# Two-layer trunk of gated dual attention and convolutional feed-forward blocks

A Trainium2 kernel in Tile, and a series of changes to it. Each change is traced through the code, then its result is given.

The kernel runs two layers over 512 tokens of width 1024, kept transposed with features on partitions. Weights stream through the `raw` ring on the sync queue; the operands of the projections are split into a rounded F32R part and a remainder, and many of these projections use a seven-product scheme in `strassen`. Each layer computes stick-breaking attention (`sb_pair`), three groups of softmax attention (`dil_unit`) combined through `ml` and `ex`, gated mixing, and a feed-forward block with a three-tap convolution. TensorE accumulates in the PSUM pools `pa` and `pt`, while ScalarE, VectorE and GpSimd do the elementwise work. Tile derives all semaphores from tile accesses, and tags with fixed buffer counts decide when a tile may take a slot.

## The inputs

The reference program's inputs, by name, type and shape:

~~~text
x: float32 [1, 512, 1024]
positions: int32 [1, 512]
norm_mix: float32 [2, 1024]
w_in: float32 [2, 1024, 5120]
b_gate: float32 [2, 2048]
w_proj_a: float32 [2, 256, 1024]
w_proj_b: float32 [2, 256, 1024]
w_out: float32 [2, 1024, 1024]
norm_ffn: float32 [2, 1024]
w_up: float32 [2, 1024, 5632]
conv_w: float32 [2, 3, 2816]
conv_b: float32 [2, 2816]
w_down: float32 [2, 2816, 1024]
norm_final: float32 [1024]
~~~

## The kernel

This version passes the check below.

~~~python
import math
from contextlib import ExitStack, nullcontext
import numpy as np
import concourse.bass as bass
import concourse.tile as tile
from concourse import mybir
from concourse._compat import with_exitstack
F32 = mybir.dt.float32
F32R = mybir.dt.float32r
BF16 = mybir.dt.bfloat16
I32 = mybir.dt.int32
AF = mybir.ActivationFunctionType
ALU = mybir.AluOpType
AX = mybir.AxisListType
PSUM = bass.MemoryType.PSUM
L = 2
T = 512
D = 1024
KD = 8
FF = 2816
MF = 22
EPS = 1e-5
NEG = -1e30
GROUPS = (4, 4, 4, 4, 3, 3)
ND = 4
V_PAIRS = ((11, 6), (7, 8))
NRING = 12
NG = 12
NVT = 8
NB = 32
NRAW = 5
H = (slice(0, 256), slice(256, 512))
LNEXP = "natural_log_exp_and_others"
MIX_ORDER = (("gate", 0), ("gate", 1), ("gate", 2), ("gate", 3), ("p", 1), ("p", 2), ("p", 0), ("p", 3))
CONVS = {0: (0, 1, 2, 3), 1: (4, 5)}
RB_K = 5
SS_M, RB_M = 1, 7
NV = 120
MAGIC = 12582912.0
PI_LO = 3.1415925
C_ID, C_M0, C_M2, C_TRI, C_STR, C_INV, C_SGN = 0, 128, 384, 512, 640, 768, 769
C_N = 770
SHUF = [i + 8 if i % 16 < 8 else i - 8 for i in range(32)]
def ffn_order():
    out, prev, g0 = [], None, 0
    for n in GROUPS:
        for i in range(n):
            out.append(("up", g0, n, g0 + i))
            if prev:
                out += [("dn", *prev, c) for c in range(4 * i // n, 4 * (i + 1) // n)]
        prev, g0 = (g0, n), g0 + n
    return out + [("dn", *prev, c) for c in range(2)]
def weight_plan():
    plan = []
    c256 = lambda c: [(256 * c, 256 * c + 256)]
    v = [("in", range(KD), c256(a) + c256(b)) for a, b in V_PAIRS]
    plan.append(v[0])
    for c in (9, 10):
        plan.append(("in", range(KD), c256(c)))
    plan.append(v[1])
    for c in (0, 3, 1, 4, 2, 5):
        plan.append(("in", range(KD), c256(c)))
    for what, mp in MIX_ORDER:
        if what == "gate":
            plan.append(("in", range(KD), c256(12 + mp)))
            plan.append(("in", range(KD), c256(16 + mp)))
        else:
            plan.append(("p", range(4), c256(mp)))
    for c in range(4):
        plan.append(("out", range(KD), c256(c)))
    for what, g0, n, c in ffn_order():
        if what == "up":
            plan.append(("up", range(KD), [(128 * c, 128 * c + 128), (FF + 128 * c, FF + 128 * c + 128)]))
        elif g0 + n < MF:
            plan.append(("dn", range(g0, g0 + n), c256(c)))
        else:
            plan.append(("dn", range(g0, g0 + n), [(512 * c, 512 * c + 512)]))
    return plan
def plan_cols(p):
    return len(p[1]) * sum(b - a for a, b in p[2])
def shape_constants():
    c = np.zeros((128, C_N), np.float32)
    p = np.arange(128)[:, None]
    f = np.arange(128)[None, :]
    c[:, C_ID:C_ID + 128] = p == f
    c[:, C_M0:C_M0 + 128] = np.where(f >= p, 0.0, NEG)
    c[:, C_M0 + 128:C_M0 + 256] = np.where(f <= p, 0.0, NEG)
    c[:, C_M2:C_M2 + 128] = np.where((f <= p) & (p % 4 == f % 4), 0.0, NEG)
    c[:, C_TRI:C_TRI + 128] = np.where(p >= f, -1.0, 0.0)
    c[:, C_STR:C_STR + 128] = np.where(p < f, 0.0, NEG)
    inv = [float.fromhex(h) for h in ("0x1.0p+0", "0x1.8d275ep-3", "0x1.34119p-5", "0x1.ddee9cp-8",
                                      "0x1.72ba44p-10", "0x1.1f91fp-12", "0x1.be2188p-15", "0x1.5a0f4ep-17")]
    for r in range(128):
        c[r, C_INV] = inv[r % 8]
        c[r, C_SGN] = -1.0 if r % 16 < 8 else 1.0
    return c
@with_exitstack
def trunk(ctx: ExitStack, tc: tile.TileContext, xt_d, pos_d, cst_d, vec_d, w_d, out_d):
    nc = tc.nc
    V, S, G, PE = nc.vector, nc.scalar, nc.gpsimd, nc.tensor
    one = ctx.enter_context(tc.tile_pool(name="one", bufs=1))
    wp = ctx.enter_context(tc.tile_pool(name="wp", bufs=3))
    sp = ctx.enter_context(tc.tile_pool(name="sp", bufs=1))
    tp = ctx.enter_context(tc.tile_pool(name="tp", bufs=2))
    dp = ctx.enter_context(tc.tile_pool(name="dp", bufs=1, space=bass.MemoryType.DRAM))
    pa = ctx.enter_context(tc.tile_pool(name="pa", bufs=4, space=PSUM))
    pt = ctx.enter_context(tc.tile_pool(name="pt", bufs=4, space=PSUM))
    cnt = [0]
    def nm(s):
        cnt[0] += 1
        return f"{s}_{cnt[0]}"
    def slot(name, dt=F32):
        return sp.tile([128, 512], dt, tag="g", name=nm(name), bufs=NG)
    def vslot(name, dt=F32):
        return sp.tile([128, 512], dt, tag="v", name=nm(name), bufs=NVT)
    def vslot_r(name):
        return vslot(name, F32R)
    def bslot(name, dt=F32):
        return sp.tile([128, 512], dt, tag="b", name=nm(name), bufs=NB)
    def bslot_r(name):
        return bslot(name, F32R)
    def scratch(name, dt=F32):
        return temp(name, dt, bufs=4, tag="S")
    def temp(name, dt=F32, bufs=None, shape=(128, 512), tag=None):
        return tp.tile(list(shape), dt, tag=tag or name, name=nm(name), bufs=bufs)
    def acc():
        return pa.tile([128, 512], F32, tag="acc", name=nm("acc"))
    def att(name):
        return pt.tile([128, 512], F32, tag="att", name=nm(name))
    cst = one.tile([128, C_N], F32, name="cst")
    vec = one.tile([128, L * NV + 8], F32, name="vec")
    nc.scalar.dma_start(vec, vec_d)
    pre = S.preload_act_table_set(LNEXP)
    x_dram = dp.tile([128, KD, T], F32, name="x_dram")
    def x_tiles():
        return [sp.tile([128, 2, T], F32, tag="x", name=nm("x"), bufs=4) for _ in range(4)]
    xp = x_tiles()
    x = [xp[k // 2][:, k % 2] for k in range(KD)]
    nc.sync.dma_start(xp[0][:, 0], xt_d[:, 0])
    ident = cst[:, C_ID:C_ID + 128]
    ones = one.tile([128, 128], F32, name="ones")
    V.memset(ones, 1.0)
    eps_t = one.tile([128, 1], F32, name="eps_t")
    V.memset(eps_t, EPS)
    half_pi = one.tile([128, 1], F32, name="half_pi")
    V.memset(half_pi, math.pi / 2)
    Ct = one.tile([128, T], F32, name="Ct")
    St = one.tile([128, T], F32, name="St")
    def rope_tables(after):
        pf = temp("pf", tag="s1")
        V.tensor_copy(pf[0:1], pos[0:1])
        ps = att("pos")
        PE.matmul(ps, ones[0:1], pf[0:1], start=True, stop=True)
        ang = temp("t1", tag="s1")
        V.tensor_scalar(ang, ps, cst[:, C_INV:C_INV + 1], None, op0=ALU.mult)
        kf = temp("t2", tag="ss")
        V.tensor_scalar(kf, ang, 1.0 / (2 * math.pi), MAGIC, op0=ALU.mult, op1=ALU.add)
        V.tensor_scalar(kf, kf, -MAGIC, None, op0=ALU.add)
        c1 = 6.28125
        c2 = float(np.float32(np.round((2 * math.pi - c1) * 2.0 ** 20) / 2.0 ** 20))
        c3 = 2 * math.pi - c1 - c2
        for c in (c1, c2, c3):
            V.scalar_tensor_tensor(ang, kf, -c, ang, op0=ALU.mult, op1=ALU.add)
        V.tensor_scalar(ang, ang, PI_LO, -PI_LO, op0=ALU.min, op1=ALU.max)
        ab = temp("t3", tag="ss")
        with tc.issue_after(after):
            S.activation(ab, ang, AF.Abs)
        S.activation(St, ang, AF.Sin)
        last = S.activation(Ct, ab, AF.Sin, bias=half_pi, scale=-1.0)
        V.tensor_scalar(St, St, cst[:, C_SGN:C_SGN + 1], None, op0=ALU.mult)
        return preload(last)
    def nat(ap):
        return ap.rearrange("p (i r) -> p r i", r=4)
    def per(ap):
        return ap.rearrange("p (r i) -> p r i", r=4)
    def norm_split(k, gcol, st):
        h, lo = bslot_r("xh"), bslot_r("xl")
        g = vec[:, gcol + k:gcol + k + 1]
        S.activation(h, x[k], AF.Copy, scale=g)
        V.scalar_tensor_tensor(lo, x[k], g, h.bitcast(F32), op0=ALU.mult, op1=ALU.subtract)
        st["x", k] = (h, lo)
    def slot_r(name):
        return slot(name, F32R)
    def sq_sum(k, st):
        a = st.setdefault("a", [])
        if k < 2:
            a.append(scratch("sqa"))
            S.activation(a[k], x[k], AF.Square)
        else:
            q = temp("sq", tag="ta")
            S.activation(q, x[k], AF.Square)
            (V if k % 2 else G).tensor_tensor(a[k % 2], a[k % 2], q, ALU.add)
    def preload(after):
        with tc.issue_after(after.ins):
            return S.preload_act_table_set(LNEXP)
    last_nv = [None]
    def r_cols(sums, n, pre):
        ps = att("ss")
        for i, a in enumerate(sums):
            for c in range(n):
                PE.matmul(ps[:, c:c + 1], a[:, 128 * c:128 * c + 128], ones[:, 0:1], start=i + c == 0,
                          stop=i == len(sums) - 1, skip_group_check=True)
        v, y, t = (temp(w, shape=(128, 8))[:, :n] for w in ("nv", "ny", "nt"))
        last_nv[0] = V.tensor_scalar(v, ps[:, :n], 1.0 / D, EPS, op0=ALU.mult, op1=ALU.add)
        with tc.issue_after(pre.ins):
            S.activation(y, v, AF.Ln)
        S.activation(y, y, AF.Exp, scale=-0.5)
        V.scalar_tensor_tensor(t, y, -0.5, v, op0=ALU.mult, op1=ALU.mult)
        V.tensor_tensor(t, t, y, ALU.mult)
        V.scalar_tensor_tensor(y, t, 1.5, y, op0=ALU.add, op1=ALU.mult)
        return y
    last_row = [None]
    last_b = []
    def r_rows(y, n):
        rp = att("rb")
        for b in range(n):
            last_row[0] = PE.transpose(rp[:, 128 * b:128 * b + 128], y[:, b:b + 1].to_broadcast([128, 128]), ident)
        return rp
    def rsq(st, pre):
        y = r_cols(st["a"], 4, pre)
        r = one.tile([128, T], F32, tag="rbc", name=nm("rbc"), bufs=1)
        rbc = S.activation(r, r_rows(y, 4), AF.Copy)
        return r, y, rbc
    wpos = [0]
    plan = weight_plan()
    offs = np.cumsum([0] + [plan_cols(p) for p in plan])
    def wraw(what, between=None):
        l, i = divmod(wpos[0], len(plan))
        wpos[0] += 1
        assert plan[i][0] == what
        n, out = plan_cols(plan[i]), []
        for c in range(0, n, 1024):
            e = min(n, c + 1024)
            raw = wp.tile([128, 1024], F32, tag="raw", name=nm("raw"), bufs=NRAW)
            o = int(offs[i]) + c
            if between and c == 0:
                nc.sync.dma_start(raw[:, :512], w_d[l, :, o:o + 512])
                between(0)
                nc.sync.dma_start(raw[:, 512:], w_d[l, :, o + 512:o + 1024])
            else:
                nc.sync.dma_start(raw[:, :e - c], w_d[l, :, o:o + e - c])
            if between:
                between(c // 1024 + 1)
            out += [raw[:, a:min(a + 512, e - c)] for a in range(0, e - c, 512)]
        return out, len(plan[i][1])
    def wsplit(src, n=512):
        hi = wp.tile([128, 512], F32R, tag="w", name=nm("hi"), bufs=NRING)
        lo = wp.tile([128, 512], F32R, tag="w", name=nm("lo"), bufs=NRING)
        S.activation(hi[:, :n], src, AF.Copy)
        V.tensor_tensor(lo[:, :n], src, hi[:, :n].bitcast(F32), ALU.subtract)
        return hi, lo
    def wchunk(what, raw=None):
        raw, nk = raw or wraw(what)
        parts = [wsplit(a, a.shape[1]) for a in raw]
        def get(m, k):
            i = m * nk + k
            return [t[:, i % 4 * 128:i % 4 * 128 + 128] for t in parts[i // 4]]
        return get
    def proj(ps, w, xs, m, k0=0, cols=slice(0, T), after=None):
        n = len(xs)
        ps = ps[:, cols]
        for k in range(n):
            h, lo = xs[k][0][:, cols], xs[k][1][:, cols]
            a, b = w(m, k0 + k)
            with tc.issue_after(after[0]) if after and k >= after[1] else nullcontext():
                PE.matmul(ps, a, h, start=k == 0, stop=False)
                PE.matmul(ps, a, lo, start=False, stop=False)
                last = PE.matmul(ps, b, h, start=False, stop=k == n - 1)
        return last
    def split(src, mk, name):
        h, lo = mk(name + "h"), mk(name + "l")
        S.activation(h, src, AF.Copy)
        V.tensor_tensor(lo, src, h.bitcast(F32), ALU.subtract)
        return h, lo
    def vproj(raw, xs, rt, evict):
        ps = [acc() for _ in range(4)]
        for k in range(KD):
            hi, lo = wsplit(raw[k])
            ops = [(b, x, w) for x, w in ((0, hi), (1, hi), (0, lo)) for b in range(4)]
            if k == KD - 1:
                ops.sort(key=lambda o: o[0])
            for i, (b, x, w) in enumerate(ops):
                PE.matmul(ps[b], xs[k][x][:, 128 * b:128 * b + 128], w, start=k == 0 and x == 0 and w is hi,
                          stop=k == KD - 1 and w is lo)
        for b in range(4):
            S.activation(evict(b), ps[b], AF.Copy, scale=rt[:, b:b + 1])
    def by_residue(src, b, dst):
        for r in range(4):
            (nc.sync if r % 2 else nc.scalar).dma_start(dst[r][32 * b:32 * b + 32], src[r::4])
    def rope(q, k, perm):
        v = nat if perm else lambda a: a
        p = per if perm else lambda a: a
        parts = [(16 * (4 * a + 2 * i + j), o[i][64 * j:64 * j + 16]) for a, o in enumerate((q, k)) for i in range(2)
                 for j in range(2)]
        o, t = temp("rot", bufs=1), temp("rott", bufs=1)
        for c, src in parts:
            nc.sync.dma_start(o[c:c + 16], src)
        V.stream_shuffle(t, o, SHUF)
        V.tensor_tensor(p(t), p(t), v(St), ALU.mult)
        V.tensor_tensor(p(o), p(o), v(Ct), ALU.mult)
        V.tensor_tensor(o, o, t, ALU.add)
        for c, dst in parts:
            nc.sync.dma_start(dst, o[c:c + 16])
    def b_ops(hk, BT, eng=G):
        def pair(n, k, src, dst, c):
            hi, lo = dst[0][:, c], dst[1][:, c]
            S.activation(hi, src, AF.Copy)
            last_b.append(V.tensor_tensor(lo, src, hi.bitcast(F32), ALU.subtract))
            if n:
                BT[n, k] = hi, lo
        def plain(k):
            t = bslot_r("Bh"), bslot_r("Bl")
            pair(None, k, hs[k], t, slice(0, T))
            for j in range(2):
                BT[f"{1 + k // 4}{j + 1}", k % 4] = [a[:, H[j]] for a in t]
        tu = [temp("T", tag="s1") for _ in range(2)]
        hs = []
        for k in range(KD):
            hs.append(hk(k))
            if k < 4:
                if k % 2 == 0:
                    t = bslot_r("Bh"), bslot_r("Bl")
                pair("11", k, hs[k][:, H[0]], t, H[k % 2])
        q = {(i, j, k): hs[4 * i + k][:, H[j]] for i in range(2) for j in range(2) for k in range(4)}
        yield
        for n, d, a, b in (("1", (0, 0), (0, 1), (0, 0)), ("2", None, (1, 1), (0, 0)), ("3", (0, 1), (1, 1), (0, 1)),
                           ("4", None, (1, 0), None)):
            if n == "4":
                for k in range(4, KD):
                    plain(k)
            for k in range(4):
                if k % 2 == 0:
                    t = bslot_r("Bh"), bslot_r("Bl")
                t2 = tu[k // 2][:, H[k % 2]]
                o = q[(*d, k)] if d else t2
                eng.tensor_tensor(o, q[(*a, k)], q[(*b, k)] if b else t2, ALU.subtract)
                pair(n, k, o, t, H[k % 2])
            if n in ("2", "3"):
                yield
        yield
    def sprod(ps, w, BT, n, start):
        a, b = w
        for k in range(4):
            hi, lo = BT[n, k]
            c = slice(128 * k, 128 * k + 128)
            PE.matmul(ps, a[:, c], hi, start=start and k == 0, stop=False, skip_group_check=True)
            PE.matmul(ps, a[:, c], lo, start=False, stop=False, skip_group_check=True)
            PE.matmul(ps, b[:, c], hi, start=False, stop=k == 3, skip_group_check=True)
    def strassen(raw, BT, out, v=lambda a: a):
        a11, a12, a21, a22 = raw
        X, Y, Z, W = (acc()[:, 0:256] for _ in range(4))
        S1 = temp("ss")
        s1 = temp("s1")
        p1, U2 = s1[:, H[0]], s1[:, H[1]]
        G.tensor_tensor(S1, a21, a22, ALU.add)
        sprod(X, wsplit(a11), BT, "11", True)
        S.activation(p1, X, AF.Copy)
        G.tensor_tensor(a21, a11, a21, ALU.subtract)
        V.tensor_tensor(a11, S1, a11, ALU.subtract)
        sprod(Y, wsplit(a11), BT, "2", True)
        V.tensor_tensor(U2, Y, p1, ALU.add)
        sprod(Z, wsplit(S1), BT, "1", True)
        V.tensor_tensor(p1, Z, U2, ALU.add)
        sprod(W, wsplit(a21), BT, "3", True)
        V.tensor_tensor(out(1, 1), v(W), v(p1), ALU.add)
        sprod(X, wsplit(a12), BT, "21", False)
        S.activation(out(0, 0), v(X), AF.Copy)
        G.tensor_tensor(a11, a12, a11, ALU.subtract)
        sprod(Z, wsplit(a11), BT, "22", False)
        V.tensor_tensor(out(0, 1), v(Z), v(U2), ALU.add)
        sprod(W, wsplit(a22), BT, "4", False)
        V.tensor_tensor(out(1, 0), v(W), v(U2), ALU.add)
    def bc(ap, n):
        return ap[:, None, :].to_broadcast([128, n, ap.shape[1]])
    def dil_unit(q, k, vv, us, kbs, mask, mst, dst, num):
        nu, nb = len(us), len(kbs) // len(us)
        W, n = nb * 128, 2 * nu
        u0 = us[0]
        nps = att("num").rearrange("p (n t) -> p n t", n=4)
        pTs = []
        pss = [att("qk") for _ in range(2)]
        for i in range(n):
            u, k0 = us[i // 2], kbs[i // 2 * nb] * 128
            for j in range(2):
                rows = slice(64 * j, 64 * j + 64)
                PE.matmul(pss[j][:, i * W:(i + 1) * W], q[i % 2][rows, u * 128:(u + 1) * 128], k[i % 2][rows, k0:k0 + W],
                          start=True, stop=True)
        for j in range(2):
            sc = scratch("sc")
            scv = sc[:, :n * W].rearrange("p (n w) -> p n w", n=n)
            V.scalar_tensor_tensor(scv, pss[j][:, :n * W].rearrange("p (n w) -> p n w", n=n), 0.125, bc(mask, n),
                                   op0=ALU.mult, op1=ALU.add)
            mj = mst[:, u0:u0 + nu, j::2]
            V.tensor_reduce(mj, scv.rearrange("p (a i) w -> p a i w", i=2), AX.X, ALU.max)
            ng = temp("ng", shape=(128, 4))
            V.tensor_scalar(ng[:, :n].rearrange("p (a i) -> p a i", i=2), mj, -1.0, None, op0=ALU.mult)
            ptp = att("pt").rearrange("p (n t) -> p n t", n=4)
            for i in range(n):
                S.activation(scv[:, i], scv[:, i], AF.Exp, bias=ng[:, i:i + 1],
                             accum_out=dst[:, us[i // 2], 2 * (i % 2) + j:2 * (i % 2) + j + 1])
                for b in range(nb):
                    PE.transpose(ptp[:, i * nb + b], scv[:, i, b * 128:(b + 1) * 128], ident)
            pT = temp("pT", shape=(128, 514), bufs=3, tag="au")[:, 0:512].rearrange("p (n t) -> p n t", n=4)
            S.activation(pT[:, :n * nb], ptp[:, :n * nb], AF.Copy)
            pTs.append(pT)
        for i in range(n):
            for b in range(nb):
                for j in range(2):
                    h = 2 * (i % 2) + j
                    PE.matmul(nps[64 * j:64 * j + 64, i], vv[kbs[i // 2 * nb + b]][:, h * 64:(h + 1) * 64],
                              pTs[j][:, i * nb + b], start=b == 0, stop=b == nb - 1, skip_group_check=True)
        for pr in range(2):
            S.activation(num[pr][:, u0 * 128:(u0 + nu) * 128].rearrange("p (a t) -> p a t", a=nu), nps[:, pr:n:2],
                         AF.Copy)
    def sb_pair(q, k, vv, pr):
        pv = att("pv")
        R = [None, None]
        Rs = [None, None]
        for i in (3, 2, 1, 0):
            n = T - 128 * i
            zs = []
            for j in range(2):
                r0 = 64 * j
                z = att("z")[:, :n]
                PE.matmul(z, k[pr][r0:r0 + 64, i * 128:(i + 1) * 128], q[pr][r0:r0 + 64, i * 128:], start=True,
                          stop=False, skip_group_check=True)
                zs.append(z)
            for j in range(2):
                PE.matmul(zs[j][:, :128], id_b, str_b, start=False, stop=False, skip_group_check=True)
            As = []
            for j in range(2):
                z = zs[j]
                e = temp("e", tag="ta")[:, :n]
                S.activation(e, z, AF.Abs)
                S.activation(e, e, AF.Exp, scale=-1.0)
                S.activation(e, e, AF.Ln, bias=1.0)
                s = scratch("sp")[:, :n]
                V.scalar_tensor_tensor(s, z, 0.0, e, op0=ALU.max, op1=ALU.add)
                sh, sl = slot_r("sh")[:, :n], slot_r("sl")[:, :n]
                S.activation(sh, s, AF.Copy)
                V.tensor_tensor(sl, s, sh.bitcast(F32), ALU.subtract)
                PE.matmul(z, tri, sh, start=False, stop=False, skip_group_check=True)
                PE.matmul(z, tri, sl, start=False, stop=i == 3, skip_group_check=True)
                if i < 3:
                    rh, rl = R[j]
                    PE.matmul(z[:, 128:], neg1, rh, start=False, stop=False, skip_group_check=True)
                    PE.matmul(z[:, 128:], neg1, rl, start=False, stop=True, skip_group_check=True)
                a = temp("A", tag="tb")[:, :n]
                S.activation(a, z, AF.Exp)
                As.append(a)
                if i == 3:
                    R[j] = (sh, sl)
                elif i:
                    G.tensor_tensor(s[:, 128:], s[:, 128:], Rs[j], ALU.add)
                    rh = temp("rh", F32R, shape=(128, 514), bufs=3, tag="au")[:, :n]
                    rl = slot_r("rl")[:, :n]
                    S.activation(rh, s, AF.Copy)
                    V.tensor_tensor(rl, s, rh.bitcast(F32), ALU.subtract)
                    R[j] = (rh, rl)
                Rs[j] = s
            for j in range(2):
                h = 2 * pr + j
                PE.matmul(pv[64 * j:64 * j + 64, i * 128:], vv[i][:, h * 64:(h + 1) * 64], As[j],
                          start=i == 3, stop=i == 0, skip_group_check=True)
        return split(pv, slot_r, "yb")
    vcol = lambda l: l * NV
    st = {}
    def load_x(i):
        if i == 0:
            nc.sync.dma_start(xp[0][:, 1], xt_d[:, 1])
        elif i < 4:
            nc.sync.dma_start(xp[i], xt_d[:, 2 * i:2 * i + 2])
    first = wraw("in", load_x)
    nc.sync.dma_start(cst, cst_d)
    pos = temp("pos", I32, tag="ss")
    nc.sync.dma_start(pos[0:1], pos_d)
    for k in range(KD):
        norm_split(k, vcol(0), st)
        sq_sum(k, st)
    tri = one.tile([128, 128], F32R, name="tri")
    V.tensor_copy(tri, cst[:, C_TRI:C_TRI + 128])
    neg1 = one.tile([128, 128], F32R, name="neg1")
    V.tensor_scalar(neg1, ones, -1.0, None, op0=ALU.mult)
    id_b = one.tile([128, 128], BF16, name="id_b")
    V.tensor_copy(id_b, ident)
    str_b = one.tile([128, 128], BF16, name="str_b")
    V.tensor_copy(str_b, cst[:, C_STR:C_STR + 128])
    def final_out(j, rp, tiles):
        for i in tiles:
            o = slot("o").rearrange("p (k t) -> p k t", k=2)
            V.tensor_tensor(o, xp[i][:, :, H[j]], rp[:, None, :].to_broadcast([128, 2, 256]), ALU.mult)
            (nc.sync if i % 2 else nc.scalar).dma_start(out_d[:, 2 * i:2 * i + 2, H[j]], o)
    for l in range(L):
        b0 = vcol(l)
        c_ffn, c_bg, c_cw, c_cb = b0 + 8, b0 + 16, b0 + 32, b0 + 98
        xs = [st["x", k] for k in range(KD)]
        r, rt, rbc = rsq(st, pre)
        va, vb = ([vslot("v") for _ in range(4)] for _ in range(2))
        vproj((first or wraw("in"))[0], xs, rt, lambda b: va[b])
        first = None
        def sb_qk(sc, late):
            w = wchunk("in")
            o = []
            for m in range(2):
                ps = acc()
                proj(ps, w, xs, m)
                t = slot("sbq")
                V.scalar_tensor_tensor(t, ps, sc, r, op0=ALU.mult, op1=ALU.mult)
                o.append(t)
            return o
        q = sb_qk(0.125, False)
        kk = sb_qk(1.0, True)
        stg = {}
        def stage(b):
            stg[b] = scratch("stg")
            return stg[b]
        vproj(wraw("in")[0], xs, rt, stage)
        for b in range(4):
            by_residue(stg[b], b, vb)
        vv = [t[:, 0:256] for t in va]
        if l == 0:
            rope_tables(rbc.ins)
        yb = [sb_pair(q, kk, vv, pr) for pr in range(2)]
        def hx(k):
            V.scalar_tensor_tensor(x[k], x[k], vec[:, b0 + k:b0 + k + 1], r, op0=ALU.mult, op1=ALU.mult)
            return x[k]
        BT = {}
        for _ in b_ops(hx, BT):
            pass
        gqk = {}
        gv = [[t[:, 256:512] for t in va]] + [[t[:, 256 * g:256 * g + 256] for t in vb] for g in range(2)]
        def group_qk(g, i):
            perm = g > 0
            if g < 2:
                o = sp.tile([128, 2, T], F32, tag="x", name=nm("qk"), bufs=4)
                o = [o[:, i] for i in range(2)]
            else:
                o = [bslot("qk") for _ in range(2)]
            if perm:
                strassen(wraw("in")[0], BT, lambda i, j: per(o[i])[:, :, 64 * j:64 * j + 64], nat)
            else:
                strassen(wraw("in")[0], BT, lambda i, j: o[i][:, H[j]])
            gqk[g, i] = o
            if i:
                rope(gqk[g, 0], o, perm)
        mst, dst = ([temp(f"{n}{g}", shape=(128, 4, 4)) for g in range(3)] for n in ("mst", "dst"))
        num = [[slot("num") for _ in range(2)] for _ in range(3)]
        tri_m = cst[:, C_M0 + 128:C_M0 + 256]
        def units(g, us):
            a = (gqk[g, 0], gqk[g, 1], gv[g])
            o = (mst[g], dst[g], num[g])
            if g:
                dil_unit(*a, us, us, cst[:, C_M2:C_M2 + 128] if g == 2 else tri_m, *o)
            else:
                for u in us:
                    dil_unit(*a, (u,), (u - 1, u) if u else (0,), cst[:, C_M0:C_M0 + 256] if u else tri_m, *o)
        ml = temp("ml", shape=(128, 3, 2, 16))
        def stats(g):
            mflat = mst[g].rearrange("p a b -> p (a b)")
            ld = temp("ld", shape=(128, 16))
            S.activation(ld, dst[g].rearrange("p a b -> p (a b)"), AF.Ln)
            if g:
                V.tensor_copy(ml[:, g, 0], mflat)
                V.tensor_tensor(ml[:, g, 1], mflat, ld, ALU.add)
                return
            m0 = temp("m0", shape=(128, 4, 2, 4))
            b4 = lambda t: t.rearrange("p (b h) -> p b h", b=4)
            V.tensor_copy(m0[:, :, 0], b4(mflat))
            V.tensor_tensor(m0[:, :, 1], b4(mflat), b4(ld), ALU.add)
            ps = att("tr0")
            for b in range(4):
                PE.transpose(ps[0:8, b * 128:(b + 1) * 128], m0[:, b].rearrange("p a b -> p (a b)"), ident)
            rows = scratch("rows")
            V.tensor_copy(per(rows[0:8]), nat(ps[0:8]))
            ps = att("tr1")
            for u in range(4):
                PE.transpose(ps[:, u * 8:(u + 1) * 8], rows[0:8, u * 128:(u + 1) * 128], ident[0:8, 0:8])
            for j in range(2):
                V.tensor_copy(b4(ml[:, 0, j]), ps[:, :32].rearrange("p (b j h) -> p b j h", b=4, j=2)[:, :, j])
        group_qk(0, 0)
        group_qk(0, 1)
        for g in range(3):
            units(g, (0, 1))
            if g < 2:
                group_qk(g + 1, 0)
            units(g, (2, 3))
            if g < 2:
                group_qk(g + 1, 1)
            stats(g)
        mx = temp("mx", shape=(128, 16))
        V.tensor_tensor(mx, ml[:, 0, 1], ml[:, 1, 1], ALU.max)
        V.tensor_tensor(mx, mx, ml[:, 2, 1], ALU.max)
        ex = temp("ex", shape=(128, 3, 2, 16))
        mxb = mx[:, None, :].to_broadcast([128, 6, 16])
        V.tensor_tensor(ex.rearrange("p g j n -> p (g j) n"), ml.rearrange("p g j n -> p (g j) n"), mxb, ALU.subtract)
        last_exp = S.activation(ex, ex, AF.Exp)
        sm = temp("sm", shape=(128, 16))
        V.tensor_tensor(sm, ex[:, 0, 1], ex[:, 1, 1], ALU.add)
        V.tensor_tensor(sm, sm, ex[:, 2, 1], ALU.add)
        V.reciprocal(sm, sm)
        V.tensor_tensor(ex[:, :, 0], ex[:, :, 0], sm[:, None, :].to_broadcast([128, 3, 16]), ALU.mult)
        ya = []
        for pr in range(2):
            a = slot("ya")
            for g in (1, 2, 0):
                ps = att("ub")
                e = scratch("uu")
                u4 = ex[:, g, 0].rearrange("p (u h) -> p u h", h=4)[:, :, 2 * pr:2 * pr + 2]
                V.tensor_copy(e.rearrange("p (u h c) -> p u h c", u=4, h=2),
                              u4[:, :, :, None].to_broadcast([128, 4, 2, 64]))
                for u in range(4):
                    PE.transpose(ps[:, u * 128:(u + 1) * 128], e[:, u * 128:(u + 1) * 128], ident)
                n = num[g][pr]
                if g == 1:
                    V.tensor_tensor(a, ps, n, ALU.mult)
                else:
                    t = temp("t0", tag="ta")
                    if g == 2:
                        V.tensor_tensor(t, ps, n, ALU.mult)
                        V.tensor_tensor(a, a, t, ALU.add)
                    else:
                        V.tensor_tensor(per(t), per(ps), nat(n), ALU.mult)
                        b_ = temp("t1", tag="tb")
                        V.tensor_tensor(nat(b_), per(a), per(t), ALU.add)
            ya.append(split(b_, slot_r, "ya"))
        gts, mixed = {}, {}
        def gates(mp):
            if mp in (1, 2):
                o = [sp.tile([128, 2, T], F32, tag="x", name=nm("gp"), bufs=4) for _ in range(2)]
                gt = [o[i // 2][:, i % 2] for i in range(4)]
            else:
                gt = [vslot("gp") if mp else sp.tile([128, 512], F32, tag="g0", name=nm("gp"), bufs=4) for _ in range(4)]
            for br in range(2):
                strassen(wraw("in")[0], BT, lambda i, j: gt[2 * br + i][:, H[j]])
            gts[mp] = gt
        def merge(mp):
            w, gt = wchunk("p"), gts[mp]
            for br, y in ((1, yb), (0, ya)):
                for j in range(2):
                    t = gt[2 * br + j]
                    c = c_bg + 8 * br + 2 * mp + j
                    with tc.issue_after(last_exp.ins):
                        last = S.activation(t, t, AF.Sigmoid, bias=vec[:, c:c + 1])
                    ps = att("yp")
                    proj(ps, w, y, j, k0=2 * br)
                    V.tensor_tensor(t, ps, t, ALU.mult)
            for j in range(2):
                V.tensor_tensor(gt[j], gt[j], gt[2 + j], ALU.add)
                mixed[2 * mp + j] = split(gt[j], bslot_r, "mx")
            return last
        for what, mp in MIX_ORDER:
            if what == "gate":
                gates(mp)
            else:
                last_act = merge(mp)
            if (what, mp) == ("p", 2):
                xp = x_tiles()
                for i in range(4):
                    nc.sync.dma_start(xp[i], (x_dram if l else xt_d)[:, 2 * i:2 * i + 2])
                    x[2 * i:2 * i + 2] = [xp[i][:, 0], xp[i][:, 1]]
        mixed = [mixed[k] for k in range(KD)]
        st = {}
        pre = preload(last_act)
        for m in range(KD):
            if m % 2 == 0:
                w = wchunk("out")
            ps = acc()
            proj(ps, w, mixed, m % 2)
            V.tensor_tensor(x[m], ps, x[m], ALU.add)
            norm_split(m, c_ffn, st)
            sq_sum(m, st)
        xs = [st["x", k] for k in range(KD)]
        r, rt, rbc = rsq(st, pre)
        BT = {}
        def hk(k):
            h = (vslot if k < NVT else slot)("h")
            V.scalar_tensor_tensor(h, x[k], vec[:, c_ffn + k:c_ffn + k + 1], r, op0=ALU.mult, op1=ALU.mult)
            return h
        stage = b_ops(hk, BT, V)
        ups = {}
        def up(m):
            if m < ND:
                au = sp.tile([128, 512], F32, tag="g0", name=nm("au"), bufs=4)
                gt = scratch("gt")
                w = wchunk("up")
                for j, (o, ps) in enumerate(((au, acc()), (gt, acc()))):
                    proj(ps, w, xs, j, after=(last_row[0].ins, 0 if m else RB_K) if m + j and m < 2 else None)
                    V.tensor_tensor(o, ps, r, ALU.mult)
            else:
                gt = temp("gt", tag="tb")
                au = temp("au", shape=(128, 514), bufs=3)
                strassen(wraw("up")[0], BT, lambda i, j: (gt if i else au)[:, H[j]])
            ups[m] = au, gt
        def conv(m):
            au, gt = ups[m]
            cw = [vec[:, c_cw + 22 * j + m:c_cw + 22 * j + m + 1] for j in range(3)]
            cv = temp("cv", tag="ta")
            S.activation(cv, au[:, 0:512], AF.Identity, scale=cw[2], bias=vec[:, c_cb + m:c_cb + m + 1])
            with tc.issue_after(last_b[-1].ins) if m < ND else nullcontext():
                V.scalar_tensor_tensor(cv[:, 1:512], au[:, 0:511], cw[1], cv[:, 1:512], op0=ALU.mult, op1=ALU.add)
            V.scalar_tensor_tensor(cv[:, 2:512], au[:, 0:510], cw[0], cv[:, 2:512], op0=ALU.mult, op1=ALU.add)
            last = S.activation(cv, cv, AF.Silu)
            V.tensor_tensor(gt, gt, cv, ALU.mult)
            gs[m] = split(gt, vslot_r if m % 4 == 3 else slot_r, "g")
            return last
        st, gs = {}, {}
        for what, g0, n, c in ffn_order():
            if what == "up":
                if c < ND:
                    next(stage)
                up(c)
                if c == ND - 1:
                    for _ in stage:
                        pass
                elif c >= ND:
                    for m in CONVS.get(c - ND, (c,)):
                        last_act = conv(m)
                continue
            ys = [gs[m] for m in range(g0, g0 + n)]
            if g0 + n < MF:
                w = wchunk("dn")
                for j in range(2):
                    m = 2 * c + j
                    ps = att("dn")
                    proj(ps, w, ys, j)
                    V.tensor_tensor(x[m], ps, x[m], ALU.add)
                continue
            if c == 0:
                pre = preload(last_act)
                ws = []
            ws.append(wchunk("dn"))
            if l + 1 < L:
                for m in range(4 * c, 4 * c + 4):
                    ps = att("dn")
                    proj(ps, ws[c], ys, m % 4)
                    V.tensor_tensor(x[m], ps, x[m], ALU.add)
                    if m % 2:
                        nc.scalar.dma_start(x_dram[:, m - 1:m + 1], xp[m // 2])
                    norm_split(m, vcol(l + 1), st)
                    sq_sum(m, st)
            elif c == 1:
                g = L * NV
                for j in range(2):
                    sums = []
                    for m in range(KD):
                        ps, xm = att("dn"), x[m][:, H[j]]
                        last = proj(ps, ws[m // 4], ys, m % 4, cols=H[j])
                        V.tensor_tensor(xm, ps[:, H[j]], xm, ALU.add)
                        q = (scratch("sqa") if m == 0 else temp("sq", tag="ta"))[:, 0:256]
                        S.activation(q, xm, AF.Square)
                        S.activation(xm, xm, AF.Copy, scale=vec[:, g + m:g + m + 1])
                        if m in (0, KD - 1):
                            sums.append(q)
                        else:
                            (G if m in (2, 4) else V).tensor_tensor(sums[0], sums[0], q, ALU.add)
                        if j and m in (SS_M, RB_M):
                            with tc.issue_after(last.ins):
                                if m == SS_M:
                                    y = r_cols(prev, 2, pre)
                                else:
                                    rp = r_rows(y, 2)[:, 0:256]
                                    final_out(0, rp, range(2))
                    prev = sums
                y = r_cols(sums, 2, pre)
                with tc.issue_after(last_nv[0].ins):
                    final_out(0, rp, (2, 3))
                final_out(1, r_rows(y, 2)[:, 0:256], range(4))
def kernel(x, positions, norm_mix, w_in, b_gate, w_proj_a, w_proj_b, w_out, norm_ffn, w_up, conv_w, conv_b, w_down,
           norm_final):
    import concourse.bacc as _bacc
    import concourse.tile as _tile
    from concourse import mybir as _mybir
    from concourse.bass_utils import run_bass_kernel_spmd as _run
    A = np.asarray
    con = np.ascontiguousarray
    cols = lambda a: A(a).reshape(-1, 128).T
    vec = np.concatenate(
        [b for l in range(L) for b in (cols(A(norm_mix)[l]), cols(A(norm_ffn)[l]), cols(A(b_gate)[l]),
                                       cols(A(conv_w)[l]), cols(A(conv_b)[l]))] + [cols(norm_final)], axis=1)
    mats = {"in": A(w_in), "p": np.concatenate([A(w_proj_a), A(w_proj_b)], axis=1), "out": A(w_out), "up": A(w_up),
            "dn": A(w_down)}
    def chunk(name, ks, rng):
        w = mats[name].reshape(L, -1, 128, mats[name].shape[2])[:, ks.start:ks.stop]
        w = np.concatenate([w[..., a:b] for a, b in rng], axis=3)
        if len(rng) == 2 and name == "in":
            return w.transpose(0, 2, 1, 3).reshape(L, 128, -1)
        w = w.reshape(L, len(ks), 128, -1, 128)
        return w.transpose(0, 2, 3, 1, 4).reshape(L, 128, -1)
    arrays = {
        "xt": con(A(x).reshape(T, KD, 128).transpose(2, 1, 0)),
        "pos": con(A(positions).reshape(1, T)),
        "cst": shape_constants(),
        "vec": con(vec),
        "w": con(np.concatenate([chunk(*p) for p in weight_plan()], axis=2)),
    }
    nc = _bacc.Bacc("TRN2", target_bir_lowering=False, num_devices=1, dynamic_dma_scratch_size=512)
    args = [nc.dram_tensor(f"in_{n}_dram", a.shape, _mybir.dt.from_np(a.dtype), kind="ExternalInput").ap()
            for n, a in arrays.items()]
    out = nc.dram_tensor("out_0_dram", (128, KD, T), F32, kind="ExternalOutput").ap()
    with _tile.TileContext(nc, schedule_with_timeline_sim=True) as tc:
        trunk(tc, *args, out)
    r = _run(nc, [{f"in_{n}_dram": a for n, a in arrays.items()}], core_ids=[0])
    return con(r.results[0]["out_0_dram"].transpose(2, 1, 0)).reshape(1, T, D)
~~~

## The check

Each version is built for the chip and then run in the instruction-level simulator with its race detector on. The run must end, and the outputs must be finite and agree with the reference within bounds. A version can fail by a data race (a PSUM bank conflict among them), a semaphore race, a deadlock, NaN or inf, wrong values, a read of memory that it has not written, or a refusal by the build. The simulator fills memory that was never written with NaN and refuses most reads of bytes that still belong to an earlier tile. Tile gives a tile its slot at its first write; tiles of one tag take their slots in the order in which the code first writes them, while other ready work may be reordered; a deadlock over slots is found when the kernel is built.

## Change 1, to the kernel above

~~~diff
--- before.py
+++ after.py
@@ -586,7 +586,27 @@
             units(g, (2, 3))
             if g < 2:
                 group_qk(g + 1, 1)
-            stats(g)
+        ml = temp("ml", shape=(128, 3, 2, 16))
+        for g in range(3):
+            dflat, mflat = dst[g].rearrange("p a b -> p (a b)"), mst[g].rearrange("p a b -> p (a b)")
+            ld = temp("ld", shape=(128, 16))
+            S.activation(ld, dflat, AF.Ln)
+            V.tensor_copy(ml[:, g, 0], mflat)
+            V.tensor_tensor(ml[:, g, 1], mflat, ld, ALU.add)
+        m0 = temp("m0", shape=(128, 4, 2, 4))
+        for j in range(2):
+            V.tensor_copy(m0[:, :, j], ml[:, 0, j].rearrange("p (b h) -> p b h", b=4))
+        ps = att("tr0")
+        for b in range(4):
+            PE.transpose(ps[0:8, b * 128:(b + 1) * 128], m0[:, b].rearrange("p a b -> p (a b)"), ident)
+        rows = scratch("rows")
+        V.tensor_copy(per(rows[0:8]), nat(ps[0:8]))
+        ps = att("tr1")
+        for u in range(4):
+            PE.transpose(ps[:, u * 8:(u + 1) * 8], rows[0:8, u * 128:(u + 1) * 128], ident[0:8, 0:8])
+        for j in range(2):
+            V.tensor_copy(ml[:, 0, j].rearrange("p (b h) -> p b h", b=4),
+                          ps[:, :32].rearrange("p (b j h) -> p b j h", b=4, j=2)[:, :, j])
         mx = temp("mx", shape=(128, 16))
         V.tensor_tensor(mx, ml[:, 0, 1], ml[:, 1, 1], ALU.max)
         V.tensor_tensor(mx, mx, ml[:, 2, 1], ALU.max)
~~~

The change drops the `stats(g)` call from the group loop and, after the loop, writes a newly requested `ml` for all three groups, with group 0 transposed through `m0` and `rows`. Two things are to be checked: whether the earlier `ml`, still requested and captured by `stats`, takes no slot the new one needs, and whether `m0` copies `ml[:, 0, j]` before the final copies overwrite it.

`ml = temp("ml", shape=(128, 3, 2, 16))` now stands twice in the layer body, under one tag with the two slots of `tp`. Tile gives a slot at the first write. The writes to the first request sit inside `stats`, which no line calls now, so that tile takes no slot. The second request is first written by `V.tensor_copy(ml[:, g, 0], mflat)`, one slot per layer. Its inputs `mst[g]` and `dst[g]` have a tag per group, so all three pairs are still held after the loop. `ld` is written three times over two slots, and the third finds a slot once the first one's add has read it.

The loop leaves the maximum in `ml[:, 0, 0]` and the maximum plus logarithm in `ml[:, 0, 1]`. `V.tensor_copy(m0[:, :, j], ...)` copies both into a separate tile. Four transposes read `m0` into `tr0`, `rows` takes that, four more fill `tr1`, and only from `tr1` are the final copies into `ml[:, 0, j]` fed. Each overwrite therefore depends on the `m0` copies, and `mx` reads the rearranged group 0 beside groups 1 and 2.

Verdict: it passes the check.

Result: the version passed the check.

## Change 2, to the kernel above

~~~diff
--- before.py
+++ after.py
@@ -658,7 +658,6 @@
                 for i in range(4):
                     nc.sync.dma_start(xp[i], (x_dram if l else xt_d)[:, 2 * i:2 * i + 2])
                     x[2 * i:2 * i + 2] = [xp[i][:, 0], xp[i][:, 1]]
-        mixed = [mixed[k] for k in range(KD)]
         st = {}
         pre = preload(last_act)
         for m in range(KD):
@@ -676,14 +675,15 @@
             h = (vslot if k < NVT else slot)("h")
             V.scalar_tensor_tensor(h, x[k], vec[:, c_ffn + k:c_ffn + k + 1], r, op0=ALU.mult, op1=ALU.mult)
             return h
-        stage = b_ops(hk, BT, V)
+        stage = b_ops(hk, BT)
         ups = {}
         def up(m):
+            au = temp("au", shape=(128, 514), bufs=3)
+            G.memset(au[:, 0:2], 0.0)
             if m < ND:
-                au = sp.tile([128, 512], F32, tag="g0", name=nm("au"), bufs=4)
                 gt = scratch("gt")
                 w = wchunk("up")
-                for j, (o, ps) in enumerate(((au, acc()), (gt, acc()))):
+                for j, (o, ps) in enumerate(((au[:, 2:514], acc()), (gt, acc()))):
                     proj(ps, w, xs, j, after=(last_row[0].ins, 0 if m else RB_K) if m + j and m < 2 else None)
                     V.tensor_tensor(o, ps, r, ALU.mult)
             else:
~~~

The change leaves `mixed` a dict, runs the feed-forward `b_ops` subtractions on GpSimd, and starts every `up(m)` with a zero-headed 514-column `au`, filled at `au[:, 2:514]` when `m < ND`. Two things are to be checked: whether the slices of `au` that `conv` reads match the columns `up` fills, and whether the `au` tiles live before the first `conv` fit three slots.

`conv` reads `au[:, 0:512]`, `au[:, 0:511]` and `au[:, 0:510]`, which expects token t in column t. For `m >= ND`, the `else` branch still requests a second `au`, and `strassen` writes its columns 0 to 511 through `(gt if i else au)[:, H[j]]`; the tile with the two zeros is not read. For `m < ND` the product goes to `au[:, 2:514]`, so token t lies in column t + 2. `cv[t]` then sums `cw[2]` times token t − 2, `cw[1]` times t − 3 and `cw[0]` times t − 4. Columns 512 and 513 are never read. `gt` is not shifted, so 4 of 22 channel blocks multiply mismatched tokens.

Before `conv(0)` stand `up(0)` to `up(4)`: six `au` tiles for three slots, as `up(4)` writes two. The fourth's memset waits for `conv(0)`, which needs `au` 0 and the edge to `last_b[-1]`. That operation needs `b` slots: 16 of `xs` plus 28 of `b_ops` exceed 32, and the matmuls of `up(3)` free `xs`. They write `acc`, not `au`, so no circle closes.

The dict `mixed` has keys 0 to 7 and indexes like a list. The kernel ends with finite but wrong outputs.

Verdict: it gives wrong values.

Result: the version gave wrong values.

~~~text
output 0 (1, 512, 1024): relative error 3.849e-01 (under 2e-2 is asked for); farthest at (0, 17, 909): 1.2138793468475342 for -0.7488521337509155
~~~

## Change 3, on top of change 1

~~~diff
--- before.py
+++ after.py
@@ -554,29 +554,6 @@
             else:
                 for u in us:
                     dil_unit(*a, (u,), (u - 1, u) if u else (0,), cst[:, C_M0:C_M0 + 256] if u else tri_m, *o)
-        ml = temp("ml", shape=(128, 3, 2, 16))
-        def stats(g):
-            mflat = mst[g].rearrange("p a b -> p (a b)")
-            ld = temp("ld", shape=(128, 16))
-            S.activation(ld, dst[g].rearrange("p a b -> p (a b)"), AF.Ln)
-            if g:
-                V.tensor_copy(ml[:, g, 0], mflat)
-                V.tensor_tensor(ml[:, g, 1], mflat, ld, ALU.add)
-                return
-            m0 = temp("m0", shape=(128, 4, 2, 4))
-            b4 = lambda t: t.rearrange("p (b h) -> p b h", b=4)
-            V.tensor_copy(m0[:, :, 0], b4(mflat))
-            V.tensor_tensor(m0[:, :, 1], b4(mflat), b4(ld), ALU.add)
-            ps = att("tr0")
-            for b in range(4):
-                PE.transpose(ps[0:8, b * 128:(b + 1) * 128], m0[:, b].rearrange("p a b -> p (a b)"), ident)
-            rows = scratch("rows")
-            V.tensor_copy(per(rows[0:8]), nat(ps[0:8]))
-            ps = att("tr1")
-            for u in range(4):
-                PE.transpose(ps[:, u * 8:(u + 1) * 8], rows[0:8, u * 128:(u + 1) * 128], ident[0:8, 0:8])
-            for j in range(2):
-                V.tensor_copy(b4(ml[:, 0, j]), ps[:, :32].rearrange("p (b j h) -> p b j h", b=4, j=2)[:, :, j])
         group_qk(0, 0)
         group_qk(0, 1)
         for g in range(3):
@@ -619,17 +596,25 @@
         V.tensor_tensor(sm, sm, ex[:, 2, 1], ALU.add)
         V.reciprocal(sm, sm)
         V.tensor_tensor(ex[:, :, 0], ex[:, :, 0], sm[:, None, :].to_broadcast([128, 3, 16]), ALU.mult)
+        uu = {}
+        for pr in range(2):
+            for g in (1, 2, 0):
+                e = scratch("uu")
+                u4 = ex[:, g, 0].rearrange("p (u h) -> p u h", h=4)[:, :, 2 * pr:2 * pr + 2]
+                u4 = u4[:, :, :, None].to_broadcast([128, 4, 2, 64])
+                ev = e.rearrange("p (u h c) -> p u h c", u=4, h=2)
+                if g == 2:
+                    S.activation(ev, u4, AF.Copy)
+                else:
+                    V.tensor_copy(ev, u4)
+                uu[g, pr] = e
         ya = []
         for pr in range(2):
             a = slot("ya")
             for g in (1, 2, 0):
                 ps = att("ub")
-                e = scratch("uu")
-                u4 = ex[:, g, 0].rearrange("p (u h) -> p u h", h=4)[:, :, 2 * pr:2 * pr + 2]
-                V.tensor_copy(e.rearrange("p (u h c) -> p u h c", u=4, h=2),
-                              u4[:, :, :, None].to_broadcast([128, 4, 2, 64]))
                 for u in range(4):
-                    PE.transpose(ps[:, u * 128:(u + 1) * 128], e[:, u * 128:(u + 1) * 128], ident)
+                    PE.transpose(ps[:, u * 128:(u + 1) * 128], uu[g, pr][:, u * 128:(u + 1) * 128], ident)
                 n = num[g][pr]
                 if g == 1:
                     V.tensor_tensor(a, ps, n, ALU.mult)
@@ -643,42 +628,41 @@
                         b_ = temp("t1", tag="tb")
                         V.tensor_tensor(nat(b_), per(a), per(t), ALU.add)
             ya.append(split(b_, slot_r, "ya"))
-        gts, mixed = {}, {}
+        gts, mixed = {}, []
         def gates(mp):
             if mp in (1, 2):
                 o = [sp.tile([128, 2, T], F32, tag="x", name=nm("gp"), bufs=4) for _ in range(2)]
                 gt = [o[i // 2][:, i % 2] for i in range(4)]
             else:
-                gt = [vslot("gp") if mp else sp.tile([128, 512], F32, tag="g0", name=nm("gp"), bufs=4) for _ in range(4)]
+                gt = [slot("gp") if mp == 3 else sp.tile([128, 512], F32, tag="g0", name=nm("gp"), bufs=4) for _ in range(4)]
             for br in range(2):
                 strassen(wraw("in")[0], BT, lambda i, j: gt[2 * br + i][:, H[j]])
-            gts[mp] = gt
-        def merge(mp):
-            w, gt = wchunk("p"), gts[mp]
-            for br, y in ((1, yb), (0, ya)):
                 for j in range(2):
                     t = gt[2 * br + j]
                     c = c_bg + 8 * br + 2 * mp + j
                     with tc.issue_after(last_exp.ins):
                         last = S.activation(t, t, AF.Sigmoid, bias=vec[:, c:c + 1])
+            gts[mp] = gt
+            return last
+        def merge(mp):
+            w, gt = wchunk("p"), gts[mp]
+            for j in range(2):
+                for br, y in enumerate((ya, yb)):
                     ps = att("yp")
                     proj(ps, w, y, j, k0=2 * br)
-                    V.tensor_tensor(t, ps, t, ALU.mult)
-            for j in range(2):
+                    V.tensor_tensor(gt[2 * br + j], ps, gt[2 * br + j], ALU.mult)
                 V.tensor_tensor(gt[j], gt[j], gt[2 + j], ALU.add)
-                mixed[2 * mp + j] = split(gt[j], bslot_r, "mx")
-            return last
+                mixed.append(split(gt[j], vslot_r if mp < 2 else bslot_r, "mx"))
         for what, mp in MIX_ORDER:
             if what == "gate":
-                gates(mp)
+                last_act = gates(mp)
             else:
-                last_act = merge(mp)
-            if (what, mp) == ("p", 2):
+                merge(mp)
+            if (what, mp) == ("gate", 2):
                 xp = x_tiles()
                 for i in range(4):
                     nc.sync.dma_start(xp[i], (x_dram if l else xt_d)[:, 2 * i:2 * i + 2])
                     x[2 * i:2 * i + 2] = [xp[i][:, 0], xp[i][:, 1]]
-        mixed = [mixed[k] for k in range(KD)]
         st = {}
         pre = preload(last_act)
         for m in range(KD):
~~~

The change removes `stats`, builds all `uu` tiles ahead of their transposes, moves the sigmoids into `gates`, appends to a list `mixed`, reassigns gate and mix slots, and reloads `xp` after gate 2. Two things are to be checked: whether the reloaded `xp` can obtain the `x` slots held by gates 1 and 2, and whether `mixed[k]` pairs with row block `k` of the `out` weights.

Tag `x` has four slots, and `gates(1)` and `gates(2)` take two tiles each. The four reloaded `xp` tiles are first written by `nc.sync.dma_start(xp[i], ...)`, which has to wait until `merge(1)` and `merge(2)` have read their gates. Those merges need `p` weights, `ya`, `yb` and the gates, none of which comes from `xp`. Weight loads written after the reload are ready work and may be ordered ahead of it. `x` is next read at `V.tensor_tensor(x[m], ps, x[m], ALU.add)`, after the merges, so the slots free two by two and no circle forms.

`merge(mp)` appends blocks 2·`mp` and 2·`mp` + 1. `MIX_ORDER` runs the merges as 1, 2, 0, 3, so positions 0 to 7 of `mixed` hold blocks 2, 3, 4, 5, 0, 1, 6, 7. In `proj`, `xs[k]` meets `w(m, k0 + k)`, and `i = m * nk + k` with `nk` = 8 selects row block `k` of the `out` weights.

Only positions 6 and 7 match. Six of the eight products in every output tile use the wrong rows, so `x` is wrong in both layers.

Verdict: it gives wrong values.

Result: the version gave wrong values.

~~~text
output 0 (1, 512, 1024): relative error 6.131e-01 (under 2e-2 is asked for); farthest at (0, 36, 363): -1.1364483833312988 for -4.230870723724365
~~~

## Change 4, to the kernel above

~~~diff
--- before.py
+++ after.py
@@ -604,12 +604,10 @@
             a = slot("ya")
             for g in (1, 2, 0):
                 ps = att("ub")
-                e = scratch("uu")
-                u4 = ex[:, g, 0].rearrange("p (u h) -> p u h", h=4)[:, :, 2 * pr:2 * pr + 2]
-                V.tensor_copy(e.rearrange("p (u h c) -> p u h c", u=4, h=2),
-                              u4[:, :, :, None].to_broadcast([128, 4, 2, 64]))
                 for u in range(4):
-                    PE.transpose(ps[:, u * 128:(u + 1) * 128], e[:, u * 128:(u + 1) * 128], ident)
+                    c = 4 * u + 2 * pr
+                    PE.transpose(ps[:, u * 128:(u + 1) * 128],
+                                 ex[:, g, 0, c:c + 2][:, :, None].to_broadcast([128, 2, 64]), ident)
                 n = num[g][pr]
                 if g == 1:
                     V.tensor_tensor(a, ps, n, ALU.mult)
~~~

The change drops the expanded tile `e` and transposes two adjacent columns of `ex`, each broadcast to 64, directly into each 128-column block of `ps`. Two things are to be checked: whether `PE.transpose` accepts a three-dimensional `[128, 2, 64]` input for a `[128, 128]` output, and whether columns `c` and `c + 1` land on the partitions that `num[g][pr]` gives those two heads.

`PE.transpose` takes its data as the matmul's stationary operand: the Trainium skill's page "TensorE: Matmul & The Clock Gate" gives a transpose as `out = in.T @ identity` and names the transposed side of a matmul as the stationary one. That operand is a [K, M] pattern, one partition dimension and one free dimension. The new input `ex[:, g, 0, c:c + 2][:, :, None].to_broadcast([128, 2, 64])` has two free dimensions: step 1 with count 2, and step 0 with count 64.

Two dimensions with counts above 1 merge only when the outer step equals the inner step times the inner count. Here that is 0 × 64 = 0 against 1, so the pair cannot become one. The kernel's other broadcast input, `y[:, b:b + 1].to_broadcast([128, 128])`, has a single free dimension of step 0, and a slice of `e` was one run of 128 elements.

The columns themselves are right: `c` and `c + 1` are heads `2 * pr` and `2 * pr + 1` of block `u`, bound for rows 0–63 and 64–127, as `num[pr]` stores them. The operand's shape is rejected while the kernel is being traced, at the first such transpose.

Verdict: the build refuses it.

Result: the version was refused by the build.

~~~text
AssertionError: matmul: the stationary operand (lhsT) lowers to [[96, 128], [1, 2], [0, 64]], which must be a [K, M] pattern with exactly one free dimension (got 3 dims including the partition dim); slice or rearrange lhsT so its free dims merge (the compiler back end: "RHS AP can only have one free dimension")
  line 799, in kernel: trunk(tc, *args, out)
  line 609, in trunk: PE.transpose(ps[:, u * 128:(u + 1) * 128],
~~~
